# A change to a kernel

A Trainium2 kernel in Tile for eight cores. Each change is traced through the code before it is run; then its result is given, and at the end why.

## The reference

~~~python
import jax, jax.numpy as jnp
from jax import lax
import numpy as np
D_MODEL = 1024
BATCH = 1
SEQ = 1024
DEPTH = 1
DEC_BATCH = 1
DEC_SEQ = 2048
PAST_LEN = 128
GRID_W = 64
N_MEM = 256
HEAD_DIM = 64
N_HEADS = 8
N_KV_HEADS = 2
ATTN_W = N_HEADS * HEAD_DIM
KV_W = N_KV_HEADS * HEAD_DIM
POOL_W = 256
POOL_WINDOWS = (2, 4, 8, 16)
POOL_GROUP = POOL_W // len(POOL_WINDOWS)
N_XHEADS = 4
XATTN_W = N_XHEADS * HEAD_DIM
MIX_W = POOL_W + ATTN_W + XATTN_W
IN_W = 2 * POOL_W + 2 * ATTN_W + 2 * KV_W + 2 * XATTN_W
Q_BLOCK = 128
ROPE_THETA = 10000.0
ROPE_PAIRS = HEAD_DIM // 4
EPS = 1e-6
kernel_name = "hybrid_pool_gqa_memory_encoder"
def rms_norm(x, g):
    xf = x.astype(jnp.float32)
    y = xf * lax.rsqrt(jnp.mean(xf * xf, axis=-1, keepdims=True) + EPS)
    return (y * g.astype(jnp.float32)).astype(x.dtype)
def axial_rope(T):
    rows = T // GRID_W
    row = jnp.repeat(jnp.arange(rows), GRID_W).astype(jnp.float32)
    col = jnp.tile(jnp.arange(GRID_W), rows).astype(jnp.float32)
    freqs = ROPE_THETA ** (-jnp.arange(ROPE_PAIRS, dtype=jnp.float32) / ROPE_PAIRS)
    ang = jnp.stack([row[:, None] * freqs, col[:, None] * freqs], axis=1)
    return jnp.cos(ang), jnp.sin(ang)
def apply_rope(x, cos, sin):
    B, T, H, D = x.shape
    xr = x.astype(jnp.float32).reshape(B, T, H, 2, 2, ROPE_PAIRS)
    a, b = xr[..., 0, :], xr[..., 1, :]
    c, s = cos[None, :, None], sin[None, :, None]
    out = jnp.stack([a * c - b * s, b * c + a * s], axis=-2)
    return out.reshape(B, T, H, D).astype(x.dtype)
def multiscale_pool(u, pool_w, pool_scale):
    B, T, _ = u.shape
    uf = u.astype(jnp.float32)
    cs = jnp.concatenate([jnp.zeros((B, 1, POOL_W), jnp.float32), jnp.cumsum(uf, axis=1)], axis=1)
    t = jnp.arange(T)
    outs = []
    for g, w in enumerate(POOL_WINDOWS):
        lo = jnp.clip(t - w // 2, 0, T)
        hi = jnp.clip(t + w - w // 2, 0, T)
        sl = slice(g * POOL_GROUP, (g + 1) * POOL_GROUP)
        csg = cs[:, :, sl]
        cnt = (hi - lo).astype(jnp.float32)[None, :, None]
        mean = (jnp.take(csg, hi, axis=1) - jnp.take(csg, lo, axis=1)) / cnt
        d = (mean - uf[:, :, sl]).astype(u.dtype)
        outs.append(jnp.einsum('btc,cd->btd', d, pool_w[g]))
    return jnp.concatenate(outs, axis=-1) * pool_scale
def block_self_attention(q, k, v):
    B, T, H, D = q.shape
    G = H // N_KV_HEADS
    nb = T // Q_BLOCK
    qb = q.reshape(B, nb, Q_BLOCK, N_KV_HEADS, G, D).transpose(1, 0, 2, 3, 4, 5)
    scale = D ** -0.5
    def one_block(qblk):
        s = jnp.einsum('bqkgd,bskd->bkgqs', qblk, k, preferred_element_type=jnp.float32) * scale
        p = jax.nn.softmax(s, axis=-1)
        return jnp.einsum('bkgqs,bskd->bqkgd', p.astype(v.dtype), v)
    o = lax.map(one_block, qb)
    return o.transpose(1, 0, 2, 3, 4, 5).reshape(B, T, H * D)
def memory_attention(q, k, v):
    B, T, XH, D = q.shape
    s = jnp.einsum('bthd,bmhd->bhtm', q, k, preferred_element_type=jnp.float32) * (D ** -0.5)
    p = jax.nn.softmax(s, axis=-1)
    return jnp.einsum('bhtm,bmhd->bthd', p.astype(v.dtype), v).reshape(B, T, XH * D)
SPLITS = [int(i) for i in np.cumsum([POOL_W, POOL_W, ATTN_W, KV_W, KV_W, ATTN_W, XATTN_W])]
def hybrid_layer(x, mem, cos, sin, norm_pre, norm_post, w_in, pool_w, pool_scale,
                 q_norm, k_norm, mem_norm, w_mem_kv, w_out):
    B, T, _ = x.shape
    h = rms_norm(x, norm_pre)
    z = jnp.einsum('btd,de->bte', h, w_in)
    u_pool, g_pool, q, k, v, g_attn, q_x, g_x = jnp.split(z, SPLITS, axis=-1)
    pool_out = multiscale_pool(u_pool, pool_w, pool_scale) * jax.nn.silu(g_pool)
    q = apply_rope(rms_norm(q.reshape(B, T, N_HEADS, HEAD_DIM), q_norm), cos, sin)
    k = apply_rope(rms_norm(k.reshape(B, T, N_KV_HEADS, HEAD_DIM), k_norm), cos, sin)
    v = v.reshape(B, T, N_KV_HEADS, HEAD_DIM)
    attn_out = block_self_attention(q, k, v) * jax.nn.silu(g_attn)
    mh = rms_norm(mem, mem_norm)
    kv_m = jnp.einsum('bmd,de->bme', mh, w_mem_kv)
    k_m, v_m = jnp.split(kv_m, [XATTN_W], axis=-1)
    M = mem.shape[1]
    x_out = memory_attention(q_x.reshape(B, T, N_XHEADS, HEAD_DIM),
                             k_m.reshape(B, M, N_XHEADS, HEAD_DIM),
                             v_m.reshape(B, M, N_XHEADS, HEAD_DIM)) * jax.nn.silu(g_x)
    mix = jnp.concatenate([pool_out, attn_out, x_out], axis=-1)
    y = jnp.einsum('bte,ed->btd', mix, w_out)
    return x + rms_norm(y, norm_post)
def run_trunk(x, mem, norm_pre, norm_post, w_in, pool_w, pool_scale,
              q_norm, k_norm, mem_norm, w_mem_kv, w_out):
    cos, sin = axial_rope(x.shape[1])
    for l in range(DEPTH):
        x = hybrid_layer(x, mem, cos, sin, norm_pre[l], norm_post[l], w_in[l], pool_w[l], pool_scale[l],
                         q_norm[l], k_norm[l], mem_norm[l], w_mem_kv[l], w_out[l])
    return x
def setup_float32(seed: int = 0) -> dict:
    key = jax.random.key(0)
    ks = jax.random.split(key, 16)
    f32 = jnp.float32
    def gain(k, shape):
        return 1.0 + 0.02 * jax.random.normal(k, shape, f32)
    return {
        "x_prompt": jax.random.normal(ks[0], (BATCH, SEQ, D_MODEL), f32),
        "x_sample": jax.random.normal(ks[1], (DEC_BATCH, DEC_SEQ, D_MODEL), f32),
        "mem_prompt": jax.random.normal(ks[2], (BATCH, N_MEM, D_MODEL), f32),
        "mem_sample": jax.random.normal(ks[3], (DEC_BATCH, N_MEM, D_MODEL), f32),
        "norm_pre": gain(ks[4], (DEPTH, D_MODEL)),
        "norm_post": gain(ks[5], (DEPTH, D_MODEL)),
        "w_in": jax.random.normal(ks[6], (DEPTH, D_MODEL, IN_W), f32) * D_MODEL ** -0.5,
        "pool_w": jax.random.normal(ks[7], (DEPTH, len(POOL_WINDOWS), POOL_GROUP, POOL_GROUP), f32) * POOL_GROUP ** -0.5,
        "pool_scale": 1.0 + 0.1 * jax.random.normal(ks[8], (DEPTH, POOL_W), f32),
        "q_norm": gain(ks[9], (DEPTH, HEAD_DIM)),
        "k_norm": gain(ks[10], (DEPTH, HEAD_DIM)),
        "mem_norm": gain(ks[11], (DEPTH, D_MODEL)),
        "w_mem_kv": jax.random.normal(ks[12], (DEPTH, D_MODEL, 2 * XATTN_W), f32) * D_MODEL ** -0.5,
        "w_out": jax.random.normal(ks[13], (DEPTH, MIX_W, D_MODEL), f32) * MIX_W ** -0.5,
    }
def reference_float32(x_prompt, x_sample, mem_prompt, mem_sample, norm_pre, norm_post, w_in, pool_w, pool_scale,
              q_norm, k_norm, mem_norm, w_mem_kv, w_out):
    y_prompt = run_trunk(x_prompt, mem_prompt, norm_pre, norm_post, w_in, pool_w, pool_scale,
                         q_norm, k_norm, mem_norm, w_mem_kv, w_out)
    y_sample = run_trunk(x_sample, mem_sample, norm_pre, norm_post, w_in, pool_w, pool_scale,
                         q_norm, k_norm, mem_norm, w_mem_kv, w_out)
    return (y_prompt, y_sample)
_drawn_inputs = setup_float32
def setup_float32(seed=0):
    import zlib
    import numpy as np
    out = dict(_drawn_inputs(seed))
    spreads = {}
    factors = {'norm_pre': 2.757, 'norm_post': 3.824, 'q_norm': 8.0, 'k_norm': 8.0, 'mem_norm': 8.0}
    for name, (base, spread) in spreads.items():
        noise = np.random.default_rng([zlib.crc32(name.encode()), seed]).standard_normal(out[name].shape)
        drawn = base * np.exp(spread * noise) if base else spread * noise
        out[name] = __import__('jax').numpy.asarray(drawn.astype(out[name].dtype))
    for name, factor in factors.items():
        out[name] = (out[name] * factor).astype(out[name].dtype)
    return out
def setup_inputs():
    return {k: jnp.asarray(v).astype(jnp.bfloat16) for k, v in setup_float32(0).items()}
def reference(**inputs):
    out = reference_float32(**{k: v.astype(jnp.float32) for k, v in inputs.items()})
    return jax.tree.map(lambda v: v.astype(jnp.bfloat16), out)
~~~

## The kernel

This version passes the check below.

~~~python
import numpy as np
import concourse.bass as bass
from concourse import mybir
from concourse.libnrt import get_dma_mask_from_physical, logical_to_physical_core_id, physical_to_logical_core_id
F32 = mybir.dt.float32
F16 = mybir.dt.float16
BF16 = mybir.dt.bfloat16
AF = mybir.ActivationFunctionType
OP = mybir.AluOpType
AX = mybir.AxisListType
GROUPS = [list(range(8))]
EPS = 1e-6
def input_shard_spec():
    ax = ("core_a", "core_b", "hbm")
    return {
        "mem_prompt": (None, ax, None),
        "mem_sample": (None, ax, None),
    }
def rope_tables():
    freqs = 10000.0 ** (-np.arange(16, dtype=np.float64) / 16)
    tab = np.zeros((8, 128, 3, 2, 64), np.float32)
    p = np.arange(128)
    for c in range(8):
        for j, t in enumerate((256 * c + p, 256 * c + 128 + p, 128 * c + p)):
            row = (t // 64)[:, None] * freqs
            col = (t % 64)[:, None] * freqs
            tab[c, :, j, 0] = np.concatenate([np.cos(row), np.cos(row), np.cos(col), np.cos(col)], 1)
            tab[c, :, j, 1] = np.concatenate([-np.sin(row), np.sin(row), -np.sin(col), np.sin(col)], 1)
    return tab.reshape(8, 128, 384)
def edge_tables():
    tab = np.ones((8, 128, 2, 5, 8), np.float32)
    for c in range(8):
        for half in range(2):
            for hi in range(2):
                w = (2, 4, 8, 16)[2 * half + hi]
                for e, (T, t0) in enumerate(((2048, 256 * c), (2048, 256 * c + 248), (1024, 128 * c), (1024, 128 * c + 120))):
                    t = t0 + np.arange(8)
                    cnt = np.clip(t + w // 2, 0, T) - np.clip(t - w // 2, 0, T)
                    tab[c, hi * 64:hi * 64 + 64, half, e] = w / cnt
                tab[c, hi * 64:hi * 64 + 64, half, 4] = 1.0 / w
    return tab.reshape(8, 128, 80)
def halo_masks():
    m = np.ones((8, 96, 1), np.float32)
    m[0, 64:72] = 0
    m[0, 80:88] = 0
    m[7, 72:80] = 0
    m[7, 88:96] = 0
    return m
U0, GP0, Q0, K0, GA0, QX0, GX0 = 0, 256, 512, 1024, 1280, 1792, 2048
TC = (8, 136, 280)
KP, VP, KM, VMEM = 0, 256, 388, 516
NT = 416
def mates(arm):
    node, phys = divmod(arm, 128)
    logical = physical_to_logical_core_id(phys, node)
    return [node * 128 + logical_to_physical_core_id(logical - logical % 8 + r, node, trn_type="TRN2") for r in range(8)]
def routes(arm):
    m = mates(arm)
    assert all(k // 8 == arm // 8 for k in m)
    return m.index(arm), m[0] % 128, get_dma_mask_from_physical(arm % 128, m[0] % 128)
def kernel(tc, ins, outs):
    nc = tc.nc
    xp, xs = ins["x_prompt"], ins["x_sample"]
    rope_d = nc.inline_tensor(rope_tables(), name="rope_tab")
    edge_d = nc.inline_tensor(edge_tables(), name="edge_tab")
    mask_d = nc.inline_tensor(halo_masks(), name="halo_mask")
    ident_d = nc.inline_tensor(np.eye(128, dtype=np.float16), name="ident_tab")
    from contextlib import ExitStack
    from itertools import chain
    es = ExitStack()
    with es:
        st = es.enter_context(tc.sbuf_pool(name="st", bufs=1))
        wk = es.enter_context(tc.sbuf_pool(name="wk", bufs=2))
        wk1 = es.enter_context(tc.sbuf_pool(name="wk1", bufs=1))
        pp = es.enter_context(tc.sbuf_pool(name="pp", bufs=6))
        wpool = tc.sbuf_pool(name="wpool", bufs=1)
        wp = wpool.__enter__()
        psA = es.enter_context(tc.psum_pool(name="psA", bufs=2))
        psB = es.enter_context(tc.psum_pool(name="psB", bufs=2))
        psC = es.enter_context(tc.psum_pool(name="psC", bufs=2))
        psD = es.enter_context(tc.psum_pool(name="psD", bufs=2))
        x_t = [st.tile([128, 1024], BF16, name=f"x{j}") for j in range(3)]
        x3 = st.tile([96, 1024], BF16, name="x3")
        ident = st.tile([128, 128], F16, name="ident")
        g18 = st.tile([18, 128], BF16, name="g18")
        nrm_qk = st.tile([128, 2, 64], BF16, name="nrm_qk")
        nc.scalar.dma_start(out=ident[:], in_=ident_d[:, :])
        nc.scalar.dma_start(out=g18[0:8, :], in_=ins["norm_pre"][0].rearrange("(a p) -> a p", p=128))
        nc.scalar.dma_start(out=g18[8:16, :], in_=ins["mem_norm"][0].rearrange("(a p) -> a p", p=128))
        nc.scalar.dma_start(out=g18[16:18, :], in_=ins["pool_scale"][0].rearrange("(a p) -> a p", p=128))
        nc.scalar.dma_start(out=nrm_qk[:, 1, :], in_=ins["k_norm"][0:1, :].broadcast_to([128, 64]))
        nc.scalar.dma_start(out=nrm_qk[:, 0, :], in_=ins["q_norm"][0:1, :].broadcast_to([128, 64]))
        pid = nc.sync.partition_id()
        nc.sync.dma_start(out=x_t[0][:], in_=xs[0, bass.ds(pid * 256, 128), :])
        nc.sync.dma_start(out=x_t[1][:], in_=xs[0, bass.ds(pid * 256 + 128, 128), :])
        w_in = wp.tile([128, 8, 2304], BF16, name="w_in")
        w_in_d = ins["w_in"][0].rearrange("(kt p) n -> p kt n", p=128)
        def load_w(c0, n):
            return nc.sync.dma_start(out=w_in[:, :, c0:c0 + n], in_=w_in_d[:, :, c0:c0 + n])
        load_w(K0, 256)
        rope = st.tile([128, 3, 2, 64], F32, name="rope")
        nc.sync.dma_start(out=rope[:].rearrange("p a b c -> p (a b c)"), in_=rope_d[bass.ds(pid, 1), :, :].rearrange("a p f -> (a p) f"))
        load_w(Q0, 512)
        load_w(GA0, 512)
        nc.sync.dma_start(out=x_t[2][:], in_=xp[0, bass.ds(pid * 128, 128), :])
        nc.sync.dma_start(out=x3[0:32, :], in_=ins["mem_prompt"][0])
        nc.sync.dma_start(out=x3[32:64, :], in_=ins["mem_sample"][0])
        nc.sync.dma_start(out=x3[64:72, :], in_=xp[0, bass.ds((pid * 128 + 1016) % 1024, 8), :])
        nc.sync.dma_start(out=x3[72:80, :], in_=xp[0, bass.ds((pid * 128 + 128) % 1024, 8), :])
        nc.sync.dma_start(out=x3[80:88, :], in_=xs[0, bass.ds((pid * 256 + 2040) % 2048, 8), :])
        nc.sync.dma_start(out=x3[88:96, :], in_=xs[0, bass.ds((pid * 256 + 256) % 2048, 8), :])
        mask = st.tile([96, 1], F32, name="mask")
        nc.sync.dma_start(out=mask[:], in_=mask_d[bass.ds(pid, 1), :, :].rearrange("a p f -> (a p) f"))
        w_mem = wp.tile([128, 8, 512], BF16, name="w_mem")
        pw = st.tile([128, 2, 128], BF16, name="pw")
        edge = st.tile([128, 2, 5, 8], F32, name="edge")
        w_out = st.tile([128, 8, 1024], BF16, name="w_out")
        gpost = st.tile([128, 1024], BF16, name="gpost")
        def order(later, earlier):
            tc.add_manual_dep(later.ins, earlier.ins.name, mybir.DependencyInfo(mybir.DependencyClass.NoSync, mybir.DependencyReason.DATA), reason="order")
        mark = {}
        def behind(send, *dmas):
            for dma in dmas:
                tc.add_manual_dep(dma.ins, send.ins.name, mybir.DependencyInfo(mybir.DependencyClass.Sync, mybir.DependencyReason.DATA), reason="send first")
        def loads2(send):
            load_x = load_w(QX0, 512)
            load_mem = nc.sync.dma_start(out=w_mem[:], in_=ins["w_mem_kv"][0].rearrange("(kt p) n -> p kt n", p=128))
            behind(send, load_x, load_mem, load_w(U0, 512))
        def loads3(send):
            pwd = ins["pool_w"][0].rearrange("(f b) c d -> b c f d", b=2)
            behind(
                send,
                nc.sync.dma_start(out=edge[:].rearrange("p a b c -> p (a b c)"), in_=edge_d[bass.ds(pid, 1), :, :].rearrange("a p f -> (a p) f")),
                *[nc.sync.dma_start(out=pw[b * 64:b * 64 + 64, :, b * 64:b * 64 + 64], in_=pwd[b]) for b in range(2)],
                nc.sync.dma_start(out=w_out[:], in_=ins["w_out"][0].rearrange("(kt p) n -> p kt n", p=128)),
                nc.sync.dma_start(out=gpost[:], in_=ins["norm_post"][0:1, :].broadcast_to([128, 1024])),
            )
        zero = st.tile([128, 512], F16, name="zero")
        nc.vector.memset(zero[:], 0.0)
        nhalf = st.tile([128, 16], F32, name="nhalf")
        nc.gpsimd.memset(nhalf[:], -0.5)
        warm = st.tile([128, 1], F32, name="warm")
        nc.gpsimd.memset(warm[:], 1.0)
        nc.gpsimd.tensor_tensor(warm[:], warm[:], nhalf[:, 0:1], OP.pow)
        nc.vector.memset(pw[:], 0.0)
        sS = st.tile([128, 512], F16, name="sS")
        sV = st.tile([128, 264], F16, name="sV")
        sP = st.tile([128, 772], F16, name="sP")
        nc.vector.memset(sS[:], 1.0)
        nc.vector.memset(sP[:, KP:VP], 1.0)
        nc.vector.memset(sP[:, VP:KM], 2.0)
        nc.vector.memset(sP[:, KM:772], 0.0)
        nc.vector.memset(sV[:], 2.0)
        GS = st.tile([128, 8, 512], F16, name="GS")
        GV = st.tile([128, 8, 264], F16, name="GV")
        GP = st.tile([128, 8, 772], F16, name="GP")
        QA = [st.tile([128, 4, 128], F16, name=f"QA{j}") for j in range(3)]
        QB = [st.tile([128, 4, 128], F16, name=f"QB{j}") for j in range(3)]
        for j in range(3):
            nc.vector.memset(QA[j][64:65, :, :], 0.0)
            nc.vector.memset(QB[j][0:64, :, :], 0.0)
        gT = st.tile([128, 18], F32, name="gT")
        fixed = tc.manual_schedule(engines={mybir.EngineType.PE, mybir.EngineType.Pool})
        fixed.__enter__()
        warmup = psC.tile([128, 512], F32, name="c")
        def keep_warm(n):
            for _ in range(n):
                nc.tensor.matmul(warmup[:], lhsT=zero[:, 0:128], rhs=zero[:], start=True, stop=True)
        keep_warm(9)
        ps = psC.tile([128, 512], F32, name="c")
        nc.tensor.matmul(ps[:, 0:18], lhsT=g18[:], rhs=ident[0:18, 0:18], start=True, stop=True)
        keep_warm(9)
        nc.vector.tensor_copy(gT[:], ps[:, 0:18])
        psch = st.tile([128, 2], F32, name="psch")
        nc.vector.tensor_scalar(psch[:], gT[:, 16:18], 0.5, None, OP.mult)
        swap = nrm_qk[:].rearrange("p a (x b i) -> p a x b i", x=2, b=2)
        tabs = [st.tile([128, 3, 2, 64], F32, name=f"tab{a}") for a in range(2)]
        hT = st.tile([128, 8, NT], F16, name="hT")
        memT = st.tile([128, 8, 64], F16, name="memT")
        def rstd_of(ssq, n, scale, rows=128, tag="rstd"):
            v = wk.tile([128, 16], F32, name="var_" + tag)
            var = nc.gpsimd.tensor_scalar(v[:rows, :n], ssq, scale, EPS, OP.mult, OP.add)
            if tag in mark:
                order(var, mark[tag])
            r = wk.tile([128, 16], F32, name=tag)
            mark["pow"] = nc.gpsimd.tensor_tensor(r[:rows, :n], v[:rows, :n], nhalf[:rows, :n], OP.pow)
            return r
        def prep(j):
            x, rows = (x_t[j], 128) if j < 3 else (x3, 96)
            junk = wk1.tile([128, 1024], BF16, name="junk")
            ssq = wk.tile([128, 1], F32, name="ssq")
            square = nc.scalar.activation(junk[:rows, :], x[:rows, :], AF.Square, accum_out=ssq[:rows, :])
            if j > 1:
                order(square, mark["sq"])
            yield
            r = rstd_of(ssq[:rows, :], 1, 1.0 / 1024, rows)
            if j == 3:
                nc.gpsimd.tensor_mul(r[:96, 0:1], r[:96, 0:1], mask[:])
            yield
            h = wk.tile([128, 1024], F16, name="h")
            scaled = nc.vector.tensor_scalar(h[:rows, :], x[:rows, :], r[:rows, 0:1], None, OP.mult)
            if j == 3:
                order(scaled, mark["h"])
            yield
            pt = psC.tile([128, 8, 128], F16, name="c")
            for kt in range(8):
                nc.tensor.transpose(pt[:, kt, 0:rows], h[:rows, kt * 128:kt * 128 + 128], ident[:rows, :rows])
            yield
            if j < 3:
                for kt in range(4, 8 * (j == 2)):
                    mark["sq"] = nc.scalar.mul(hT[:, kt, TC[j]:TC[j] + 128], pt[:, kt, :], gT[:, kt:kt + 1])
                for a in range(0, 4 if j == 2 else 8, 4):
                    mark["h"] = nc.vector.tensor_mul(hT[:, a:a + 4, TC[j]:TC[j] + 128], pt[:, a:a + 4, :], gT[:, a:a + 4].unsqueeze(2).broadcast_to([128, 4, 128]))
            else:
                nc.vector.tensor_mul(memT[:], pt[:, :, 0:64], gT[:, 8:16].unsqueeze(2).broadcast_to([128, 8, 64]))
                for src, dst in ((64, 272), (72, 408), (80, 0), (88, 264)):
                    nc.vector.tensor_mul(hT[:, :, dst:dst + 8], pt[:, :, src:src + 8], gT[:, 0:8].unsqueeze(2).broadcast_to([128, 8, 8]))
            yield
        def idle(n):
            for _ in range(n):
                yield
        def tok_mm(ps, j, c0, n):
            for kt in range(8):
                nc.tensor.matmul(ps, lhsT=hT[:, kt, TC[j]:TC[j] + 128], rhs=w_in[:, kt, c0:c0 + n], start=kt == 0, stop=kt == 7)
        def rope_apply(out, z, j, a, nh, eng):
            sq = wk.tile([128, nh * 64], F32, name="sq_%d" % a)
            nc.scalar.activation(sq[:, :nh * 64], z, AF.Square)
            yield
            ss = wk.tile([128, 16], F32, name=f"ss{a}")
            nc.vector.tensor_reduce(ss[:, :nh], sq[:, :nh * 64].rearrange("p (h d) -> p h d", d=64), AX.X, OP.add)
            r = rstd_of(ss[:, :nh], nh, 1.0 / 64, tag=f"rstd_h{a}")
            yield
            t1 = wk.tile([128, nh * 64], F32, name="t1_%d" % a)
            t2 = wk.tile([128, nh * 64], F32, name="t2_%d" % a)
            if eng is nc.gpsimd:
                zs = wk1.tile([128, 512], F32, name="zs")
                nc.scalar.copy(zs[:], z)
                z = zs[:]
            zv = z.rearrange("p (h d) -> p h d", d=64)
            z5 = z.rearrange("p (h x b i) -> p h x b i", x=2, b=2, i=16)
            t15 = t1[:, :nh * 64].rearrange("p (h d) -> p h d", d=64)
            t25 = t2[:, :nh * 64].rearrange("p (h x b i) -> p h x b i", x=2, b=2, i=16)
            C = tabs[a][:, j, 0, :].unsqueeze(1).broadcast_to([128, nh, 64])
            S = tabs[a][:, j, 1, :].rearrange("p (x b i) -> p x b i", x=2, b=2)
            first = eng.tensor_mul(t15, zv, C)
            if eng is nc.gpsimd:
                order(first, mark["pow"])
            yield
            for b in range(2):
                second = eng.tensor_mul(t25[:, :, :, b, :], z5[:, :, :, 1 - b, :],
                                        S[:, :, b, :].unsqueeze(1).broadcast_to([128, nh, 2, 16]))
                if eng is nc.gpsimd:
                    order(second, mark["pow"])
            yield
            eng.tensor_add(t1[:, :nh * 64], t1[:, :nh * 64], t2[:, :nh * 64])
            last = eng.tensor_mul(out, t15, r[:, :nh].unsqueeze(2).broadcast_to([128, nh, 64]))
            if eng is nc.gpsimd:
                mark["rstd_h0"] = last
            elif nh == 8:
                mark["q0"] = last
            yield
        def kv(j, pool, tag):
            ps = pool.tile([128, 512], F32, name=tag)
            tok_mm(ps[:, 0:256], j, K0, 256)
            kr = wk.tile([128, 128], F16, name="kr")
            yield
            yield from rope_apply(kr[:].rearrange("p (h d) -> p h d", d=64), ps[:, 0:128], j, 1, 2, nc.vector)
            yield from idle(1 if j < 2 else 4)
            if j < 2:
                vdst = sV[:, j * 132:j * 132 + 132]
                ka, kb = sS[0:64, j * 128:j * 128 + 128], sS[64:128, 256 + j * 128:256 + j * 128 + 128]
            else:
                vdst = sP[:, VP:VP + 132]
                ka, kb = sP[0:64, 0:128], sP[64:128, 128:256]
            pt = psC.tile([128, 128], F16, name="c")
            nc.tensor.transpose(pt[:], kr[:], ident[:])
            yield
            nc.vector.tensor_copy(ka, pt[0:64, :])
            moved = nc.scalar.copy(kb, pt[64:128, :])
            if j == 1:
                mark["sq"] = moved
            nc.scalar.copy(vdst.rearrange("p (h d) -> p h d", d=66)[:, :, 0:64], ps[:, 128:256].rearrange("p (h d) -> p h d", d=64))
            yield
        def memkv():
            ps = psC.tile([128, 512], F32, name="c")
            for f in range(2):
                for kt in range(8):
                    nc.tensor.matmul(ps[:, f * 64:f * 64 + 64], lhsT=w_mem[:, kt, f * 128:f * 128 + 128], rhs=memT[:, kt, :], start=kt == 0, stop=kt == 7)
                yield
            nc.scalar.copy(sP[:, KM:KM + 128], ps[:, 0:128])
            ps2 = psC.tile([128, 512], F32, name="c")
            for kt in range(8):
                nc.tensor.matmul(ps2[0:64, 0:256], lhsT=memT[:, kt, :], rhs=w_mem[:, kt, 256:512], start=kt == 0, stop=kt == 7)
            yield
            nc.scalar.copy(sP[0:64, VMEM:VMEM + 256], ps2[0:64, 0:256])
            yield
        def gather(dst, src, stream):
            with tc.collective(replica_groups=GROUPS, shared_outs=[dst[:]], sems=1, stream=stream) as cc:
                (recv,) = cc.sems
                inc = cc.remote_dma_broadcast_einops(dst[:], src[:], remote_sem=recv, repeat="R p f -> S p R f")
                cc.wait_inc(recv, inc, acquire=[dst[:]])
            return cc.last_trigger
        def qproj(j, pool, tag, eng):
            ps = pool.tile([128, 512], F32, name=tag)
            for kt in range(8):
                nc.tensor.matmul(ps[:], lhsT=hT[:, kt, TC[j]:TC[j] + 128], rhs=w_in[:, kt, Q0:Q0 + 512], start=kt == 0, stop=kt == 7)
                if kt % 2:
                    yield
            qr = wk.tile([128, 4, 2, 64], F16, name="qr")
            yield from rope_apply(qr[:].rearrange("p a b d -> p b a d"), ps[:], j, 0, 8, eng)
            yield from idle(6)
            pt = psA.tile([128, 4, 128], F16, name="a") if j == 0 else psC.tile([128, 4, 128], F16, name="c")
            for p in range(4):
                nc.tensor.transpose(pt[:, p, :], qr[:, p, :, :].rearrange("p b d -> p (b d)"), ident[:])
            yield
            nc.scalar.copy(QA[j][0:64, :, :], pt[0:64, :, :])
            (nc.vector.tensor_copy if j == 0 else nc.scalar.copy)(QB[j][64:128, :, :], pt[64:128, :, :])
            yield
        gate = [st.tile([128, 768], F16, name=f"gate{j}") for j in range(3)]
        def silu2(out, z, n, split=False):
            if split:
                t = wk.tile([128, 512], F16, name="tanh16")
                zs = wk.tile([128, 512], F16, name="z16")
                order(nc.scalar.activation(t[:, :n], z, AF.Tanh, scale=0.5), mark["sq"])
                nc.scalar.copy(zs[:, :n], z)
                yield
                nc.scalar.add(t[:, :n], t[:, :n], 1.0)
                yield
                order(nc.vector.tensor_mul(out, t[:, :n], zs[:, :n]), mark["h"])
            else:
                t = wk.tile([128, 512], F32, name="tanh")
                nc.scalar.activation(t[:, :n], z, AF.Tanh, scale=0.5)
                yield
                order(nc.vector.scalar_tensor_tensor(out, t[:, :n], 1.0, z, OP.add, OP.mult), mark["q0"])
        def gates(j, c0, n, o):
            ps = psC.tile([128, 512], F32, name="c")
            for kt in range(8):
                nc.tensor.matmul(ps[:, 0:n], lhsT=hT[:, kt, TC[j]:TC[j] + 128], rhs=w_in[:, kt, c0:c0 + n], start=kt == 0, stop=kt == 7)
                if kt % 2:
                    yield
            yield from silu2(gate[j][:, o:o + n], ps[:, 0:n], n, j > 0)
            yield
        QX = st.tile([128, 2, NT], F16, name="QX")
        def feat_mm(ps, c0):
            for kt in range(8):
                nc.tensor.matmul(ps[:, 0:NT], lhsT=w_in[:, kt, c0:c0 + 128], rhs=hT[:, kt, :], start=kt == 0, stop=kt == 7)
                if kt % 2:
                    yield
        def qx():
            for f in range(2):
                ps = psB.tile([128, 512], F32, name="b")
                yield from feat_mm(ps, QX0 + f * 128)
                nc.scalar.mul(QX[:, f, :], ps[:, 0:NT], 0.125)
                yield
        mixP = st.tile([128, 2, NT], F16, name="mixP")
        pools = {}
        def pool(f):
            ps = psC.tile([128, 512], F32, name="c")
            yield from feat_mm(ps, GP0 + f * 128)
            gp = wk.tile([128, NT], F16, name="gp")
            yield from silu2(gp[:], ps[:, 0:NT], NT)
            yield
            ps = psC.tile([128, 512], F32, name="c")
            yield from feat_mm(ps, U0 + f * 128)
            u = wk.tile([128, NT], F32, name="u")
            nc.scalar.copy(u[:], ps[:, 0:NT])
            yield
            s = wk.tile([128, NT], F32, name="s0")
            nc.gpsimd.tensor_add(s[:, 1:NT], u[:, 0:NT - 1], u[:, 1:NT])
            lo, hi = 1, NT
            if f == 0:
                s2 = wk.tile([128, NT], F32, name="s1")
                nc.gpsimd.tensor_add(s2[64:128, 2:NT - 1], s[64:128, 1:NT - 2], s[64:128, 3:NT])
                yield
                nc.gpsimd.tensor_copy(s[64:128, 2:NT - 1], s2[64:128, 2:NT - 1])
            else:
                s2 = wk.tile([128, NT], F32, name="s1")
                nc.gpsimd.tensor_add(s2[:, 2:NT - 1], s[:, 1:NT - 2], s[:, 3:NT])
                yield
                s = wk.tile([128, NT], F32, name="s0")
                nc.gpsimd.tensor_add(s[:, 4:NT - 3], s2[:, 2:NT - 5], s2[:, 6:NT - 1])
                s2 = wk.tile([128, NT], F32, name="s1")
                yield
                nc.gpsimd.tensor_add(s2[64:128, 8:NT - 8], s[64:128, 4:NT - 12], s[64:128, 12:NT - 4])
                nc.gpsimd.tensor_copy(s[64:128, 8:NT - 8], s2[64:128, 8:NT - 8])
            for e, c in enumerate((8, 256, 280, 400)):
                nc.gpsimd.tensor_mul(s[:, c:c + 8], s[:, c:c + 8], edge[:, f, e, :])
            yield
            d = wk.tile([128, NT], F16, name="d")
            nc.vector.scalar_tensor_tensor(d[:, 8:408], s[:, 8:408], edge[:, f, 4, 0:1], u[:, 8:408], OP.mult, OP.subtract)
            yield
            pools[f] = pool_out(f, d, gp)
        def pool_out(f, d, gp):
            ps = psC.tile([128, 512], F32, name="c")
            nc.tensor.matmul(ps[:, 8:408], lhsT=pw[:, f, :], rhs=d[:, 8:408], start=True, stop=True)
            yield
            nc.vector.scalar_tensor_tensor(mixP[:, f, 8:408], ps[:, 8:408], psch[:, f:f + 1], gp[:, 8:408], OP.mult, OP.mult)
            yield
        nk = (16, 16, 8)
        def keys(j, b, kt):
            if j < 2:
                r, i = kt // 2, kt % 2
                k = GS[0:65, r, i * 128:i * 128 + 128] if b == 0 else GS[:, r, 256 + i * 128:256 + i * 128 + 128]
                v = GV[:, r, i * 132 + b * 66:i * 132 + b * 66 + 65]
            else:
                k = GP[0:65, kt, 0:128] if b == 0 else GP[:, kt, 128:256]
                v = GP[:, kt, VP + b * 66:VP + b * 66 + 65]
            return k, v
        def keys4(j, b, c):
            if j < 2:
                return GS[0:65, 2 * c:2 * c + 2, 0:256] if b == 0 else GS[:, 2 * c:2 * c + 2, 256:512]
            return GP[0:65, 4 * c:4 * c + 4, 0:128] if b == 0 else GP[:, 4 * c:4 * c + 4, 128:256]
        def maxes():
            post = []
            for j in range(3):
                nch = nk[j] // 4
                for b in range(2):
                    Q = QA[j][0:65] if b == 0 else QB[j][:]
                    mx = wk.tile([128, 4, 4], F32, name="mx")
                    for h in range(4):
                        for c in range(nch):
                            if j + b == 0 and c % 2:
                                ps = psD.tile([128, 512], F32, name="d")
                            else:
                                ps = psA.tile([128, 512], F32, name="a")
                            nc.tensor.matmul(ps[:], lhsT=Q[:, h, :], rhs=keys4(j, b, c), start=True, stop=True)
                            top = nc.vector.reduce_max(mx[:, h, c:c + 1], ps[:], AX.X)
                            if j + b + h == 0 and c < 2:
                                order(top, mark["h"])
                            yield
                            if post:
                                next(post[0], None) or post.pop()
                    post.append(max_row(j, b, mx[:, :, 0:nch]))
            for _ in post[0]:
                yield
        def max_row(j, b, mx):
            mneg = wk.tile([128, 4], F16, name="mneg")
            nc.vector.tensor_reduce(mneg[:], mx, AX.X, OP.max, negate=True)
            for _ in range(2):
                yield True
            ps = psA.tile([128, 512], F32, name="a")
            for h in range(4):
                nc.tensor.matmul(ps[0:65, h * 128:h * 128 + 128], lhsT=mneg[:, h:h + 1].broadcast_to([128, 65]), rhs=ident[:], start=True, stop=True)
            if b == 0:
                nc.scalar.copy(QA[j][64:65, :, :].rearrange("p h q -> p (h q)"), ps[64:65, :])
            else:
                nc.scalar.copy(QB[j][0:1, :, :].rearrange("p h q -> p (h q)"), ps[0:1, :])
            rows.add((j, b))
            yield True
        mixT = [st.tile([128, 6, 128], F16, name=f"mixT{j}") for j in range(3)]
        def attend():
            todo = [(j, b, kt) for j in range(3) for b in range(2) for kt in range(nk[j])]
            ready, ends = [], []
            acc = None
            def scores(j, b, kt):
                assert (j, b) in rows
                Q = QA[j][0:65] if b == 0 else QB[j][:]
                ps = psB.tile([128, 512], F32, name="b")
                nc.tensor.matmul(ps[:], lhsT=keys(j, b, kt)[0], rhs=Q.rearrange("p h q -> p (h q)"), start=True, stop=True)
                P = pp.tile([128, 4, 128], F16, name="P")
                nc.scalar.activation(P[:].rearrange("p h q -> p (h q)"), ps[:], AF.Exp)
                ready.append(P)
            scores(*todo[0])
            scores(*todo[1])
            for i, (j, b, kt) in enumerate(todo):
                if kt == 0:
                    acc = psD.tile([128, 4, 65], F32, name="d")
                    nc.tensor.matmul(acc[:].rearrange("p h d -> p (h d)"), lhsT=zero[:, 0:128], rhs=zero[:, 0:260], start=True, stop=False, skip_group_check=True)
                if i + 2 < len(todo):
                    scores(*todo[i + 2])
                P = ready.pop(0)
                for h in range(4):
                    nc.tensor.matmul(acc[:, h, :], lhsT=P[:, h, :], rhs=keys(j, b, kt)[1], start=False, stop=kt == nk[j] - 1, skip_group_check=True)
                if ends:
                    next(ends[0], None) or ends.pop()
                if kt == nk[j] - 1:
                    ends.append(finish(j, b, acc))
                yield
            for _ in ends[0]:
                yield
        done = set()
        rows = set()
        def finish(j, b, acc):
            rs = wk.tile([128, 4], F32, name="rs")
            nc.vector.reciprocal(rs[:], acc[:, :, 64])
            mix = wk.tile([128, 4, 64], F16, name="mix")
            nc.vector.tensor_mul(mix[:], acc[:, :, 0:64], rs[:].unsqueeze(2).broadcast_to([128, 4, 64]))
            nc.vector.tensor_mul(mix[:], mix[:], gate[j][:, b * 256:b * 256 + 256].rearrange("p (h d) -> p h d", d=64))
            yield True
            pt = psD.tile([128, 2, 128], F16, name="d")
            for i in range(2):
                nc.tensor.transpose(pt[:, i, :], mix[:, 2 * i:2 * i + 2, :].rearrange("p h d -> p (h d)"), ident[:])
            nc.vector.tensor_copy(mixT[j][:, 2 * b:2 * b + 2, :], pt[:])
            done.add((j, b))
            yield True
        VM = st.tile([128, 2, 2, 256], F16, name="VM")
        def mem_values():
            for q in range(4):
                for s in range(2):
                    src = GP[32 * s:32 * s + 32, :, VMEM:VMEM + 256].rearrange("p (t q) f -> p t q f", q=4)[:, :, q, :]
                    nc.sync.dma_start(out=VM[32 * q:32 * q + 32, s, :, :], in_=src)
        def memattn(j):
            s = 1 if j < 2 else 0
            mneg = wk.tile([128, 4], F32, name="mnegx")
            l = wk.tile([128, 4], F32, name="l")
            P = wk1.tile([128, 4, 256], F16, name="Px")
            for h in range(4):
                f, o = h // 2, h % 2 * 64
                ps = psC.tile([128, 512], F32, name="c")
                nc.tensor.matmul(ps[:, 0:256], lhsT=QX[o:o + 64, f, TC[j]:TC[j] + 128],
                                 rhs=GP[o:o + 64, :, KM + f * 64 + s * 32:KM + f * 64 + s * 32 + 32], start=True, stop=True)
                nc.vector.tensor_reduce(mneg[:, h:h + 1], ps[:, 0:256], AX.X, OP.max, negate=True)
                nc.scalar.activation(P[:, h, :], ps[:, 0:256], AF.Exp, bias=mneg[:, h:h + 1], accum_out=l[:, h:h + 1])
                yield
            pt = psC.tile([128, 8, 128], F16, name="c")
            for h in range(4):
                for t in range(2):
                    nc.tensor.transpose(pt[:, 2 * h + t, :], P[:, h, t * 128:t * 128 + 128], ident[:])
            yield
            PT = wk1.tile([128, 8, 128], F16, name="PT")
            nc.vector.tensor_copy(PT[:], pt[:])
            yield
            acc = psC.tile([128, 4, 64], F32, name="c")
            for h in range(4):
                for t in range(2):
                    nc.tensor.matmul(acc[:, h, :], lhsT=PT[:, 2 * h + t, :], rhs=VM[:, s, t, h * 64:h * 64 + 64], start=t == 0, stop=t == 1)
            yield
            rs = wk.tile([128, 4], F32, name="rsx")
            nc.vector.reciprocal(rs[:], l[:])
            nc.vector.tensor_scalar(rs[:], rs[:], 0.5, None, OP.mult)
            yield
            mix = wk.tile([128, 4, 64], F16, name="mixx")
            nc.vector.tensor_mul(mix[:], acc[:], rs[:].unsqueeze(2).broadcast_to([128, 4, 64]))
            nc.vector.tensor_mul(mix[:], mix[:], gate[j][:, 512:768].rearrange("p (h d) -> p h d", d=64))
            yield
            pt = psC.tile([128, 2, 128], F16, name="c")
            for i in range(2):
                nc.tensor.transpose(pt[:, i, :], mix[:, 2 * i:2 * i + 2, :].rearrange("p h d -> p (h d)"), ident[:])
            nc.vector.tensor_copy(mixT[j][:, 4:6, :], pt[:])
            yield
        def to_rank0(dsts, srcs, stream):
            engines = [routes(k) for k in range(512)]
            with tc.collective(replica_groups=GROUPS, shared_outs=[d[:] for d in dsts], sems=len(dsts), stream=stream) as cc:
                for arm in tc.SwitchCoreId([mybir.EngineType.Pool]):
                    rank, home, mask = engines[int(arm)]
                    for recv, dst, src in zip(cc.sems, dsts, srcs):
                        cc.remote_dma_fused([bass.RemoteDMATransfer(
                            dma_engine_mask=mask, srcs=[src],
                            dsts=[bass.Dst(dst[:, rank, :], rid=arm.pa.rid, pnc=home % 8, write_sem=recv.sem)])])
                    if rank == 0:
                        for recv, dst in zip(cc.sems, dsts):
                            cc.wait_inc(recv, sum(bin(routes(m)[2]).count("1") for m in mates(int(arm))), acquire=[dst[:]])
        def outproj(j, pool, tag):
            ps = [pool.tile([128, 512], F32, name=tag) for _ in range(2)]
            order = (0, 1, 6, 7, 2, 3, 4, 5)
            def part(i, n):
                kt = order[i]
                lhsT = mixP[:, kt, TC[j]:TC[j] + 128] if kt < 2 else mixT[j][:, kt - 2, :]
                nc.tensor.matmul(ps[n][:], lhsT=lhsT, rhs=w_out[:, kt, n * 512:n * 512 + 512], start=i == 0, stop=i == 7)
            for i in range(6):
                part(i, 0)
                part(i, 1)
                yield
            ssq = wk.tile([128, 2], F32, name="ssqy")
            junk = wk1.tile([128, 1024], BF16, name="junk")
            for n in range(2):
                part(6, n)
                part(7, n)
                nc.scalar.activation(junk[:, 0:512], ps[n][:], AF.Square, accum_out=ssq[:, n:n + 1])
                yield
            v = wk.tile([128, 2], F32, name="var_y")
            nc.gpsimd.tensor_scalar(v[:, 0:1], ssq[:, 0:1], 1024 * EPS, None, OP.add)
            nc.gpsimd.tensor_scalar(v[:, 1:2], ssq[:, 1:2], v[:, 0:1], 1.0 / 1024, OP.add, OP.mult)
            r = wk.tile([128, 1], F32, name="rstd_y")
            nc.gpsimd.tensor_tensor(r[:], v[:, 1:2], nhalf[:, 0:1], OP.pow)
            yield
            y = wk.tile([128, 1024], F16, name="y")
            ob = wk.tile([128, 1024], BF16, name="ob")
            parts = (slice(0, 256), slice(256, 1024)) if j == 2 else (slice(0, 1024),)
            hi = slice(512, 1024)
            nc.scalar.mul(y[:, hi], ps[1][:], r[:, 0:1])
            for c in (slice(0, 256), slice(256, 512)):
                nc.vector.scalar_tensor_tensor(y[:, c], ps[0][:, c], r[:, 0:1], gpost[:, c], OP.mult, OP.mult)
                nc.vector.tensor_add(ob[:, c], y[:, c], x_t[j][:, c])
            nc.vector.tensor_mul(y[:, hi], y[:, hi], gpost[:, hi])
            nc.vector.tensor_add(ob[:, hi], y[:, hi], x_t[j][:, hi])
            yield
            to_rank0(R[j], [ob[:, c] for c in parts], f"o{j}")
            if j < 2:
                dst = outs[1][0].rearrange("(r t p) f -> t p r f", t=2, p=128)[j]
            else:
                dst = outs[0][0].rearrange("(r p) f -> p r f", p=128)
            for n, c in enumerate(parts):
                nc.sync.dma_start(out=dst[:, :, c], in_=R[j][n][:], cond=pid < 1)
        def run(*gens):
            for g in gens:
                for _ in g:
                    pass
        def some(gen, n):
            for _ in range(n):
                next(gen)
        R = []
        top, att = maxes(), attend()
        q = [qproj(0, psB, "b", nc.vector), qproj(1, psB, "b", nc.gpsimd), qproj(2, psB, "b", nc.gpsimd)]
        ga = [gates(j, GA0, 512, 0) for j in range(3)]
        gx = [gates(j, GX0, 256, 512) for j in range(3)]
        kvs = [kv(0, psA, "a"), kv(1, psA, "a"), kv(2, psC, "c")]
        run(prep(0), prep(1))
        nc.gpsimd.tensor_scalar(nrm_qk[:, 0, :], nrm_qk[:, 0, :], 0.125, None, OP.mult)
        for a in (1, 0):
            nc.gpsimd.tensor_mul(tabs[a][:, :, 0, :], rope[:, :, 0, :], nrm_qk[:, a, :].unsqueeze(1).broadcast_to([128, 3, 64]))
            tv = tabs[a][:, :, 1, :].rearrange("p j (x b i) -> p j x b i", x=2, b=2)
            rv = rope[:, :, 1, :].rearrange("p j (x b i) -> p j x b i", x=2, b=2)
            for b in range(2):
                nc.gpsimd.tensor_mul(tv[:, :, :, b, :], rv[:, :, :, b, :], swap[:, a, :, 1 - b, :].unsqueeze(1).broadcast_to([128, 3, 2, 16]))
        some(kvs[0], 1)
        some(kvs[1], 1)
        some(q[0], 3)
        run(kvs[0])
        some(q[0], 2)
        some(q[1], 1)
        run(kvs[1])
        send_k = gather(GS, sS, "s")
        some(q[1], 3)
        preps = prep(2), prep(3)
        some(q[0], 4)
        some(preps[0], 2)
        some(q[1], 2)
        send_v = gather(GV, sV, "v")
        order(send_v, send_k)
        loads2(send_v)
        some(preps[1], 2)
        some(ga[0], 4)
        some(ga[1], 1)
        run(q[0])
        some(preps[0], 1)
        some(ga[1], 3)
        run(ga[0], preps[0])
        def lane1():
            yield from q[1]
            yield from q[2]
            yield from qx()
            yield from memattn(0)
            yield from pool(0)
            yield from pool(1)
            yield from pools[0]
        def lane2():
            yield from kvs[2]
            yield from ga[1]
            yield from preps[1]
            yield from ga[2]
            yield from memkv()
            loads3(gather(GP, sP, "p"))
            mem_values()
            for j in range(3):
                yield from gx[j]
        def lane3():
            wpool.__exit__(None, None, None)
            rp = es.enter_context(tc.sbuf_pool(name="rp", bufs=1, reuse_waits="tile"))
            R.extend([rp.tile([128, 8, 1024], BF16, name=f"R{j}")] for j in range(2))
            R.append([rp.tile([128, 8, n], BF16, name=f"R2_{n}") for n in (256, 768)])
            yield from idle(12)
            yield from pools[1]
            while (0, 1) not in done:
                yield
            yield from outproj(0, psC, "c")
            yield from memattn(1)
            yield from memattn(2)
            while (1, 1) not in done:
                yield
            yield from outproj(1, psA, "a")
        def lanes():
            a, b = lane1(), lane2()
            live = [a, b]
            while live:
                for g in list(live):
                    try:
                        next(g)
                        yield
                    except StopIteration:
                        live.remove(g)
            yield from lane3()
        work, due = lanes(), 0.0
        for i in range(80 + 22):
            next(top, None)
            if i == 12:
                fixed.__exit__(None, None, None)
            if i >= 22:
                next(att, None)
            due += 1.9 if i < 22 else 2
            while due >= 1:
                due -= 1
                next(work, None)
        run(top, work)
        tail = outproj(2, psC, "c")
        some(tail, 6)
        run(att, tail)
~~~

## The check

Each version is built for the chip and then run in the instruction-level simulator with its race detector on. The run must end, and the outputs must be finite and agree with the reference within bounds. A version can fail by a data race, a semaphore race, a deadlock, NaN or inf, wrong values, a read of memory that it has not written, or a refusal by the build. The simulator fills memory that was never written with NaN and refuses most reads of bytes that still belong to an earlier tile. Tile gives a tile its slot at its first write; tiles of one tag take their slots in the order in which the code first writes them, while other ready work may be reordered; a deadlock over slots is found when the kernel is built.

## Change 1, to the kernel above

~~~diff
--- before.py
+++ after.py
@@ -265,7 +265,7 @@
             kr = wk.tile([128, 128], F16, name="kr")
             yield
             yield from rope_apply(kr[:].rearrange("p (h d) -> p h d", d=64), ps[:, 0:128], j, 1, 2, nc.vector)
-            yield from idle(1 if j < 2 else 4)
+            yield from idle(1 if j < 2 else 2)
             if j < 2:
                 vdst = sV[:, j * 132:j * 132 + 132]
                 ka, kb = sS[0:64, j * 128:j * 128 + 128], sS[64:128, 256 + j * 128:256 + j * 128 + 128]
@@ -349,8 +349,14 @@
         def qx():
             for f in range(2):
                 ps = psB.tile([128, 512], F32, name="b")
-                yield from feat_mm(ps, QX0 + f * 128)
-                nc.scalar.mul(QX[:, f, :], ps[:, 0:NT], 0.125)
+                for kt in range(8):
+                    for c, n in ((8, 256), (280, 128)):
+                        nc.tensor.matmul(ps[:, c:c + n], lhsT=w_in[:, kt, QX0 + f * 128:QX0 + f * 128 + 128], rhs=hT[:, kt, c:c + n],
+                                         start=kt == 0, stop=kt == 7, skip_group_check=True)
+                    if kt % 2:
+                        yield
+                for c, n in ((8, 256), (280, 128)):
+                    nc.scalar.mul(QX[:, f, c:c + n], ps[:, c:c + n], 0.125)
                 yield
         mixP = st.tile([128, 2, NT], F16, name="mixP")
         pools = {}
@@ -639,16 +645,20 @@
         def lane1():
             yield from q[1]
             yield from q[2]
-            yield from qx()
-            yield from memattn(0)
+            while "halo" not in done:
+                yield
             yield from pool(0)
             yield from pool(1)
             yield from pools[0]
+            yield from memattn(0)
+            yield from pools[1]
         def lane2():
+            yield from ga[1]
+            yield from ga[2]
+            yield from qx()
             yield from kvs[2]
-            yield from ga[1]
             yield from preps[1]
-            yield from ga[2]
+            done.add("halo")
             yield from memkv()
             loads3(gather(GP, sP, "p"))
             mem_values()
@@ -659,8 +669,6 @@
             rp = es.enter_context(tc.sbuf_pool(name="rp", bufs=1, reuse_waits="tile"))
             R.extend([rp.tile([128, 8, 1024], BF16, name=f"R{j}")] for j in range(2))
             R.append([rp.tile([128, 8, n], BF16, name=f"R2_{n}") for n in (256, 768)])
-            yield from idle(12)
-            yield from pools[1]
             while (0, 1) not in done:
                 yield
             yield from outproj(0, psC, "c")
@@ -687,7 +695,7 @@
                 fixed.__exit__(None, None, None)
             if i >= 22:
                 next(att, None)
-            due += 1.9 if i < 22 else 2
+            due += 1.6 if i < 22 else 2
             while due >= 1:
                 due -= 1
                 next(work, None)
~~~

### Trace

1. The hunks, in order.
 - `kv`: idle for j == 2 goes from 4 to 2, which only moves the transpose of `kr` in the issue order.
 - `qx`: one 416-column group per f becomes two column groups in one psB bank, 8..264 and 280..408. They are interleaved over kt with `skip_group_check=True`, and two ACT copies into `QX` follow.
 - `lane1`: `qx` goes out and waits on `"halo"` in `done`; `memattn(0)` moves behind `pools[0]`, and `pools[1]` comes in.
 - `lane2`: order becomes ga[1], ga[2], qx, kvs[2], preps[1], the halo mark, memkv.
 - `lane3`: loses its idle and `pools[1]`.
 - Pacing is 1.6 instead of 1.9 for i < 22.

2. `kv` hunk. `kr` is written by the last multiply of `rope_apply`, traced before the transpose at either idle count, so Tile sees the read after the write. While `kv(2)` holds its psC `ps`, it needs a second psC slot for `pt`. The other psC user beside it is the `pt` of q[2], copied out in the next step. No circular wait appears.

3. `qx`, coverage. `memattn` reads `QX[..., TC[j]:TC[j]+128]`, which is 8..136, 136..264 and 280..408. The copies write 8..264 and 280..408, so every byte read is written under that name. The halo columns of `QX` are no longer written, and no line reads them.

4. `qx`, inputs. It now runs before `preps[1]`, so which `hT` columns are ready? prep(0) writes 8..136, prep(1) 136..264 and `preps[0]` 280..408, all traced before `lanes()` starts. prep(3) writes 0..8, 264..272, 272..280 and 408..416, all disjoint from the reads. `w_in` at QX0 is loaded by `load_w(QX0, 512)` in `loads2`, also earlier. Operands are legal: F16 moving, BF16 stationary, N of 256 and 128, with fp32 output inside one 2 KiB bank (byte offsets 32 and 1120).

5. `qx`, the accumulation bits. Both ranges use `start=kt == 0` in the same bank and all four quadrants (M = 128). The Trainium skill's page on PSUM states that a start matmul clears the written bits over the whole 2 KiB bank on the quadrants it writes, whatever columns it names. Run f = 0 by hand.
 - kt = 0, c = 8, start: all bits are cleared; columns 8..264 get product 0 and their bits are set.
 - kt = 0, c = 280, start: all bits of the bank are cleared again, columns 8..264 included. Data there stays; columns 280..408 are written and their bits set.
 - kt = 1, c = 8, no start: the bits of 8..264 are clear, so product 1 overwrites product 0 and sets the bits.
 - kt = 1, c = 280: bits are set, so it adds.
 - kt = 4, middle: both ranges add.
 - kt = 7: both add. Columns 8..264 hold the sum over kt = 1..7 and columns 280..408 the sum over 0..7.
 f = 1 repeats this in its own psB tile. So is the sample's q_x short of its first 128 contraction rows? Nothing re-adds them, and `skip_group_check=True` names the group check as skipped. The same skill page says two groups open at once in one bank and quadrant cannot both use the start flag, and that no error is raised.

6. Size of that loss. Rows of `hT` have scale about 2.757 and `w_in` about 1/32, so q_x has a spread near 2.757 and the missing eighth a spread near 0.97. `mem_norm` is about 8, so k_m has a spread near 8. A memory score is a sum of 64 products times 0.125, so its spread is about 22 and the error in it about 7.8. The exponent in `memattn` makes this softmax sharp, and an error of several units changes which memory row wins. This affects all four heads of j = 0 and j = 1, a quarter of the mix rows, followed by a norm with gain about 3.8. The sample output changes by an amount far beyond rounding; its values stay finite, since the row maximum comes from the same scores.

7. `lane1`, the wait. `while "halo" not in done: yield` ends because `lane2` alternates with it and sets the mark after preps[1]. Lane2 counts: ga[1] has 3 yields left, ga[2] 7, qx 10, kvs[2] 10, preps[1] 3, so the mark comes near its step 34. `loads3` runs about four steps later. pool(0) first reads `edge` after about eleven of its own yields, so the load is traced first. `pw` is read later still.

8. `memattn(0)` moved later. `GP` and `VM` are written at `gather(GP, ...)` and `mem_values()`, before two pools' worth of steps pass. `gate[0]` 512..768 is written by gx[0] within about six steps after that, also before. `mixP` for both f is written by `pools[0]` and `pools[1]` in lane1, before lane3 runs `outproj(0)`. `pools[1]` exists because pool(1) ran to its end.

9. Pacing. The maxes of j = 1 start at i = 32. By then about 55 work steps are done, 28 in lane1, and q[1] needs 11. The maxes of j = 2 start at i = 64. The gather of `GP` falls near work step 76, about i = 43, and q[2] ends near step 56. So `QA[2]` and `GP` are traced before their reads.

10. End loops and psB slots. `while (1, 1) not in done` could spin in `run(top, work)` if attention had not got there. Job (1, 1) ends near attention step 66, i near 88, below 102, so it ends. psB is shared by q[1], q[2], qx and the score tiles. Each is emptied by ACT or DVE without needing another psB slot, so no slot cycle is seen.

11. Weighing. Races, unwritten reads and hangs all close on the lines above. The one fault is certain on every schedule: the second start in `for c, n in ((8, 256), (280, 128))` wipes the bits of the first range, so kt = 0 is lost for the sample's memory queries. The forecast is a run that ends with finite outputs and a wrong sample result.

Verdict before the run: it gives wrong values (chance of passing: 3 in 100).

### Result

The version gave wrong values.

~~~text
AssertionError: relative error 7.389955e-01 > 2e-2
assert 0.7389954991767801 < 0.02
~~~

## Trying a fix

Step 5 found this fault: the start at column 280 clears the bits of columns 8..264, losing kt = 0. The relative error 7.389955e-01 against 2e-2 fits step 6's estimate. The repair must leave one start per `ps` tile, on the first matmul issued.

~~~diff
--- before.py
+++ after.py
@@ -353,5 +353,5 @@
                     for c, n in ((8, 256), (280, 128)):
                         nc.tensor.matmul(ps[:, c:c + n], lhsT=w_in[:, kt, QX0 + f * 128:QX0 + f * 128 + 128], rhs=hT[:, kt, c:c + n],
-                                         start=kt == 0, stop=kt == 7, skip_group_check=True)
+                                         start=kt == 0 and c == 8, stop=kt == 7, skip_group_check=True)
                     if kt % 2:
                         yield
~~~

The start at column 8 clears the bits of the whole bank. The first matmul at column 280 then finds its bits clear and overwrites, and every later matmul adds, so both ranges hold all eight products. The risk is a reordering of the two kt = 0 matmuls, or a fault in the moved lanes that the wrong values hid. Queue order and the counts of steps 7 to 10 speak against both. Chance of passing: 88 in 100.

The patched version passed the check.

The run confirms the flag change together with the rest of the change; the patched version was not run on a chip. It cures the fault and keeps the interleaving, the skipped halo columns, the lanes and the pacing. "must leave one start per `ps` tile" is too strong: `memkv` starts twice in one `ps`, the second time after the first sum is complete. The patch relies on the matmul at column 8 being issued first.

## Why change 1 failed

The Trainium skill's page on PSUM gives the deciding rule: a start clears written bits, not data, over the whole bank on each quadrant written. Before the change, one group over all `NT` columns had a single start, so no second one could fall inside an unfinished sum. A chip would be harmed: the page reports the clearing as measured on trn2, with no error raised (not run here).

The trace in hindsight. Step 5 decided it; its account of `kt` 0, 1, 4 and 7 recounts correctly. Step 6's sizes hold: 2.757 × 8 × 8 × 0.125 is about 22, and the lost eighth gives about 7.8.

One count is slightly off. Step 7 says `pool(0)` first reads `edge` "after about eleven of its own yields"; it yields 4 + 1 + 1 + 4 + 1 times and once more in the `f == 0` branch, so twelve. The conclusion stands.

The patched version keeps the new lane order, waits and pacing of steps 2 and 7 to 10, so their doubts are settled as far as the simulator shows. No step rested on left-out lines.

To carry over. When a change interleaves two accumulation groups in one PSUM bank and a shared quadrant, check whether either group's start matmul falls between the other group's first and last matmuls, even if their columns are disjoint.
